# A change to a kernel

A Trainium2 kernel in Tile for eight cores. Each change is traced through the code before it is run; then its result is given, and at the end why.

## The inputs

From the reference program:

~~~python
D_MODEL = 1024
BATCH = 1
SEQ = 512
DEPTH = 2
LRU_WIDTH = D_MODEL // 2
LRU_BLOCKS = 8
LRU_BLOCK = LRU_WIDTH // LRU_BLOCKS
CONV_WIDTH = 4
LRU_C = 8.0
RET_HEADS = 8
RET_DIM = 64
RET_WIDTH = RET_HEADS * RET_DIM
RET_CHUNK = 128
RET_THETA = 10000.0
AB_IN = 2 * LRU_WIDTH + 4 * RET_WIDTH
AB_OUT = LRU_WIDTH + RET_WIDTH
NSA_HEADS = 16
NSA_KV_GROUPS = 4
NSA_HEAD_DIM = 64
NSA_REP = NSA_HEADS // NSA_KV_GROUPS
KV_WIDTH = NSA_KV_GROUPS * NSA_HEAD_DIM
CMP_LEN = 32
CMP_STRIDE = 16
SLC_LEN = 64
SLC_TOPK = 16
WINDOW = 512
NSA_QBLOCK = 32
ROPE_THETA = 500000.0
ROT_DIM = NSA_HEAD_DIM // 4
NSA_IN = NSA_HEADS * NSA_HEAD_DIM + 6 * KV_WIDTH + 3 * NSA_HEADS
FFN_HIDDEN = ((8 * D_MODEL // 3 + 255) // 256) * 256
EPS = 1e-6
NEG = -1e30
BIG = 1e30
N_EVEN = (DEPTH + 1) // 2
N_ODD = DEPTH // 2
kernel_name = 'hybrid_rglru_retention_nsa'
~~~

The reference program's inputs, by name, type and shape, before any split over the cores:

~~~text
x: bfloat16 [1, 512, 1024]
attn_norm: bfloat16 [2, 1024]
ab_w_in: bfloat16 [1, 1024, 3072]
conv_w: bfloat16 [1, 4, 512]
conv_b: bfloat16 [1, 512]
gate_a_w: bfloat16 [1, 8, 64, 64]
gate_a_b: bfloat16 [1, 512]
gate_x_w: bfloat16 [1, 8, 64, 64]
gate_x_b: bfloat16 [1, 512]
lru_lambda: bfloat16 [1, 512]
ab_w_out: bfloat16 [1, 1024, 1024]
nsa_w_in: bfloat16 [1, 1024, 2608]
cmp_pe_k: bfloat16 [1, 32, 64]
cmp_k_w1: bfloat16 [1, 2048, 64]
cmp_k_w2: bfloat16 [1, 64, 64]
cmp_pe_v: bfloat16 [1, 32, 64]
cmp_v_w1: bfloat16 [1, 2048, 64]
cmp_v_w2: bfloat16 [1, 64, 64]
nsa_w_out: bfloat16 [1, 1024, 1024]
ffn_norm: bfloat16 [2, 1024]
ffn_w1: bfloat16 [2, 1024, 2816]
ffn_w3: bfloat16 [2, 1024, 2816]
ffn_w2: bfloat16 [2, 2816, 1024]
final_norm: bfloat16 [1024]
~~~

## The kernel

This version passes the check below.

~~~python
import math
import numpy as np
import ml_dtypes
import concourse.bass as bass
from concourse import mybir
BF = mybir.dt.bfloat16
F32 = mybir.dt.float32
AF = mybir.ActivationFunctionType
OP = mybir.AluOpType
AX = mybir.AxisListType
GROUP = [list(range(8))]
EPS = 1e-6
BIGNEG = -float(2.0 ** 100)
CORES = ("core_a", "core_b", "hbm")
def input_shard_spec():
    return {
        "x": (None, CORES, None),
        "conv_w": (None, None, CORES),
        "conv_b": (None, CORES),
        "gate_a_w": (None, CORES, None, None),
        "gate_a_b": (None, CORES),
        "gate_x_w": (None, CORES, None, None),
        "gate_x_b": (None, CORES),
        "lru_lambda": (None, CORES),
        "ffn_w1": (None, None, CORES),
        "ffn_w3": (None, None, CORES),
    }
def _bf(a):
    return np.ascontiguousarray(a).astype(ml_dtypes.bfloat16)
def _tables():
    t = {}
    t["ident"] = np.eye(128)
    k = np.arange(128)[:, None]
    q = np.arange(128)[None, :]
    t["mask"] = np.where(q <= k, 0.0, BIGNEG)
    pos = np.arange(512)
    end = np.arange(31) * 16 + 31
    mc = np.where(end[None, :] <= pos[:, None], 0.0, BIGNEG)
    t["maskc"] = mc.reshape(4, 128, 31).transpose(1, 0, 2).reshape(128, 124)
    inv = 10000.0 ** (-np.arange(0, 64, 2) / 64.0)
    ang = (pos[:, None] * inv).T
    c = np.concatenate([np.cos(ang), np.cos(ang)], 0)
    s = np.concatenate([np.sin(ang), np.sin(ang)], 0)
    t["rcos"] = np.concatenate([c, c * 0.125], 0)
    t["rsin"] = np.concatenate([s, s * 0.125], 0)
    p = np.zeros((128, 128))
    for b in (0, 64):
        for d in range(32):
            p[b + d + 32, b + d] = -1.0
            p[b + d, b + d + 32] = 1.0
    t["rperm"] = p
    inv = 500000.0 ** (-np.arange(0, 16, 2) / 16.0)
    ang = (pos[:, None] * inv).T
    c = np.concatenate([np.cos(ang), np.cos(ang), np.ones((48, 512))], 0)
    s = np.concatenate([np.sin(ang), np.sin(ang), np.zeros((48, 512))], 0)
    t["ncos"] = np.concatenate([c, c], 0)
    t["nsin"] = np.concatenate([s, s], 0)
    p = np.zeros((128, 128))
    for b in (0, 64):
        for d in range(8):
            p[b + d + 8, b + d] = -1.0
            p[b + d, b + d + 8] = 1.0
    t["nperm"] = p
    q31 = np.ones((128, 1))
    q31[:31] = 0.0
    t["q31"] = np.repeat(q31, 2, 1)
    names = ["ident", "rcos", "rsin", "rperm", "ncos", "nsin", "nperm", "mask", "maskc", "q31"]
    cols, off = {}, 0
    for n in names:
        cols[n] = (off, t[n].shape[1])
        off += t[n].shape[1]
    big = np.concatenate([t[n] for n in names], 1)
    dec = np.zeros((8, 128, 512))
    for h in range(8):
        lg = math.log1p(-(2.0 ** (-5.0 - h)))
        d = np.arange(512)[None, :] - np.arange(128)[:, None]
        dec[h] = np.where(d >= 0, np.exp(np.maximum(d, 0) * lg), 0.0)
    return cols, _bf(big), _bf(dec.reshape(8 * 128, 512))
def kernel(tc, ins, outs):
    nc = tc.nc
    cols, big_np, dec_np = _tables()
    big_d = nc.inline_tensor(big_np, name="const_tables")
    dec_d = nc.inline_tensor(dec_np, name="const_decay")
    nbig = big_np.shape[1]
    out = outs[0]
    def gate(dma, after):
        tc.add_manual_dep(dma.ins, after.ins.name,
                          mybir.DependencyInfo(mybir.DependencyClass.Sync, mybir.DependencyReason.DATA),
                          reason="pace weight loads")
    from contextlib import ExitStack
    with ExitStack() as st:
        W = st.enter_context(tc.sbuf_pool(name="weights", bufs=1))
        T = st.enter_context(tc.sbuf_pool(name="work", bufs=1))
        T2 = st.enter_context(tc.sbuf_pool(name="work2", bufs=2))
        st.enter_context(tc.manual_schedule(engines={mybir.EngineType.Activation, mybir.EngineType.SP, mybir.EngineType.DVE, mybir.EngineType.PE}))
        pid = nc.sync.partition_id()
        xm = T.tile([64, 1024], BF, name="xm")
        nc.sync.dma_start(out=xm[:], in_=ins["x"][0])
        gain_r = W.tile([40, 128], BF, name="gain_r")
        nc.scalar.dma_start(out=gain_r[0:16], in_=ins["attn_norm"].rearrange("l (k p) -> (l k) p", p=128))
        big = W.tile([128, nbig], BF, name="big")
        nc.sync.dma_start(out=big[:, 0:128], in_=big_d[:, 0:128])
        nab = cols["rperm"][0] + 128
        def tab(n):
            o, w = cols[n]
            return big[:, o:o + w]
        ident = tab("ident")
        small = W.tile([128, 16], BF, name="small")
        nc.vector.memset(small[:], 0.0)
        gw = W.tile([128, 128], BF, name="gw")
        nc.vector.memset(gw[:], 0.0)
        nc.scalar.dma_start(out=small[64:128, 6:7], in_=ins["lru_lambda"].rearrange("o c -> c o"), allow_slow_non_contiguous=True)
        wab = W.tile([128, 8, 384], BF, name="wab")
        dec = W.tile([128, 512], BF, name="dec")
        pe_r = W.tile([32, 128], BF, name="pe_r")
        order = [1, 0, 2, 3, 5, 4]
        def load_wab(i):
            eng, p_ = nc.sync, pid
            return eng.dma_start(
                out=wab[:, :, i * 64:(i + 1) * 64],
                in_=ins["ab_w_in"][0, :, bass.ds(p_ * 64 + order[i] * 512, 64)].rearrange("(k p) c -> p k c", p=128))
        for i in range(4):
            load_wab(i)
        nc.scalar.dma_start(out=small[0:64, 0:4], in_=ins["conv_w"][0].rearrange("k c -> c k"), allow_slow_non_contiguous=True)
        nc.scalar.dma_start(out=small[0:64, 4:5], in_=ins["conv_b"].rearrange("o c -> c o"), allow_slow_non_contiguous=True)
        nc.sync.dma_start(out=gw[0:64, 64:128], in_=ins["gate_a_w"][0, 0])
        nc.sync.dma_start(out=gw[0:64, 0:64], in_=ins["gate_x_w"][0, 0])
        nc.sync.dma_start(out=small[64:128, 5:6], in_=ins["gate_a_b"].rearrange("o c -> c o"), allow_slow_non_contiguous=True)
        nc.sync.dma_start(out=small[0:64, 5:6], in_=ins["gate_x_b"].rearrange("o c -> c o"), allow_slow_non_contiguous=True)
        def load_late():
            r = [nc.sync.dma_start(out=big[:, 128:nab], in_=big_d[:, 128:nab]), load_wab(5), load_wab(4)]
            r.append(nc.sync.dma_start(out=dec[:], in_=dec_d[bass.ds(pid * 128, 128), :]))
            nc.sync.dma_start(out=gain_r[16:32], in_=ins["ffn_norm"].rearrange("l (k p) -> (l k) p", p=128))
            nc.sync.dma_start(out=gain_r[32:40], in_=ins["final_norm"].rearrange("(k p) -> k p", p=128))
            nc.sync.dma_start(out=pe_r[:, 0:64], in_=ins["cmp_pe_k"][0])
            nc.sync.dma_start(out=pe_r[:, 64:128], in_=ins["cmp_pe_v"][0])
            return r
        ones = W.tile([128, 128], BF, name="ones")
        nc.vector.memset(ones[:], 1.0)
        avg = W.tile([128, 128], BF, name="avg")
        nc.vector.memset(avg[:], 1.0 / 1024)
        ones_f = W.tile([128, 1], F32, name="ones_f")
        nc.vector.memset(ones_f[:], 1.0)
        eps = W.tile([128, 1], F32, name="eps")
        nc.vector.memset(eps[:], EPS)
        avgf = W.tile([128, 1], F32, name="avgf")
        nc.vector.memset(avgf[:], 1.0 / 128)
        avg64 = W.tile([128, 128], BF, name="avg64")
        nc.vector.memset(avg64[:], 1.0 / 64)
        wos, w1, w3 = {}, {}, {}
        w2 = W.tile([128, 8, 3, 1024], BF, name="w2")
        w2s = [w2, w2]
        wn = W.tile([128, 8, 518], BF, name="wn")
        c1 = W.tile([128, 32, 128], BF, name="c1")
        c2k = W.tile([128, 128], BF, name="c2k")
        nc.vector.memset(c1[:], 0.0)
        nc.vector.memset(c2k[:], 0.0)
        c2v = W.tile([128, 64], BF, name="c2v")
        nc.vector.memset(c2v[:], 0.0)
        hid2 = W.tile([128, 8, 64], BF, name="hid2")
        nc.gpsimd.memset(hid2[:], 0.0)
        def load_wo():
            r = []
            wo = wos[0] = W.tile([128, 8, 1024], BF, tag="wo", name="wo")
            for q in range(4):
                for half in range(2):
                    r.append(nc.sync.dma_start(
                        out=wo[half * 64:half * 64 + 64, 2 * q:2 * q + 2],
                        in_=ins["ab_w_out"][0, half * 512 + q * 128:half * 512 + q * 128 + 128, :].rearrange("(r p) n -> p r n", p=64)))
            return r
        def load_w13(l):
            w1[l] = W.tile([128, 8, 352], BF, tag="w1", name="w1")
            w3[l] = W.tile([128, 8, 352], BF, tag="w3", name="w3")
            return [nc.sync.dma_start(out=w[l][:, 4 * h:4 * h + 4], in_=ins[n][l, 512 * h:512 * h + 512].rearrange("(k p) f -> p k f", p=128))
                    for h in range(2) for w, n in ((w1, "ffn_w1"), (w3, "ffn_w3"))]
        def load_w2(l, j, lo=0, hi=8):
            kk = 96 if j == 2 else 128
            return [nc.sync.dma_start(out=w2s[l][0:kk, c, j], in_=ins["ffn_w2"][l, c * 352 + j * 128:c * 352 + j * 128 + kk, :]) for c in range(lo, hi)]
        src_n = ins["nsa_w_in"][0]
        def re_n(a):
            return a.rearrange("(k p) c -> p k c", p=128)
        def load_wn(js):
            r = []
            g64 = (pid // 2) * 64
            for i, j in ((128, 2), (192, 4), (256, 0), (320, 1), (384, 3), (448, 5)):
                if i in js:
                    r.append(nc.sync.dma_start(out=wn[:, :, i:i + 64], in_=re_n(src_n[:, bass.ds(g64 + (1024 + j * 256), 64)])))
            return r
        def load_wq():
            return [nc.sync.dma_start(out=wn[:, :, 0:128], in_=re_n(src_n[:, bass.ds(pid * 128, 128)])),
                    nc.sync.dma_start(out=wn[:, :, 512:518], in_=re_n(src_n[:, bass.ds(pid * 6 + 2560, 6)]), allow_slow_non_contiguous=True)]
        ntr = cols["mask"][0]
        def load_ntab(i):
            a, b = ((nab, ntr), (ntr, nbig))[i]
            return [nc.sync.dma_start(out=big[:, a:b], in_=big_d[:, a:b])]
        def load_cmp():
            r = []
            for h in range(2):
                r.append(nc.sync.dma_start(out=c1[0:64, 16 * h:16 * h + 16, 0:64], in_=ins["cmp_k_w1"][0, 1024 * h:1024 * h + 1024].rearrange("(l d) e -> d l e", d=64)))
                r.append(nc.sync.dma_start(out=c1[64:128, 16 * h:16 * h + 16, 64:128], in_=ins["cmp_v_w1"][0, 1024 * h:1024 * h + 1024].rearrange("(l d) e -> d l e", d=64)))
            r.append(nc.sync.dma_start(out=c2k[0:64, 0:64], in_=ins["cmp_k_w2"][0]))
            r.append(nc.sync.dma_start(out=c2v[64:128, :], in_=ins["cmp_v_w2"][0]))
            return r
        def load_wno():
            wno = wos[1] = W.tile([128, 8, 1024], BF, tag="wo", name="wno")
            return [nc.sync.dma_start(out=wno[:, 2 * i:2 * i + 2], in_=ins["nsa_w_out"][0, 256 * i:256 * i + 256].rearrange("(r p) n -> p r n", p=128)) for i in range(4)]
        def paced(mm, load):
            for d in load():
                gate(d, mm)
        def prime(func):
            d = T2.tile([1, 1], F32, tag="prime", name="prime")
            nc.scalar.activation(d[:], ones_f[0:1], func)
        def load_wno():
            wno = wos[1] = W.tile([128, 8, 1024], BF, tag="wo", name="wno")
            return [nc.sync.dma_start(out=wno[:, 4 * i:4 * i + 4], in_=ins["nsa_w_out"][0, 512 * i:512 * i + 512].rearrange("(r p) n -> p r n", p=128)) for i in range(2)]
        qq = W.tile([128, 2, 512], BF, name="qq")
        kk = W.tile([128, 2, 512], BF, name="kk")
        kvc = W.tile([128, 512], BF, name="kvc")
        va = W.tile([128, 4, 2, 65], BF, name="va")
        kcp = W.tile([128, 128], BF, name="kcp")
        ge = W.tile([128, 128], BF, name="ge")
        vca = W.tile([128, 65], BF, name="vca")
        gt = W.tile([128, 4, 6], F32, name="gt")
        for t in (qq, kk):
            nc.gpsimd.memset(t[64:128], 0.0)
        pc = W.tile([128, 8, 128], BF, name="pc")
        nc.gpsimd.memset(pc[:], 0.0)
        nc.gpsimd.memset(kcp[:], 0.0)
        nc.gpsimd.memset(ge[:], 0.0)
        nc.gpsimd.memset(vca[:], 0.0)
        nc.gpsimd.memset(vca[0:31, 64:65], 1.0)
        nc.gpsimd.memset(va[:], 1.0)
        hT = T.tile([128, 8, 64], F32, name="hT")
        gT = W.tile([128, 40], F32, name="gT")
        def bcast_t(ap):
            return ap.unsqueeze(2).to_broadcast([128, 8, 64])
        def bcast_k(ap):
            return ap.unsqueeze(1).to_broadcast([128, 8, 64])
        last = {}
        def warm(P, src, n):
            ps = P.tile([128, 512], F32, tag="m", bufs=4, name="warm")
            for i in range(n):
                mm = nc.tensor.matmul(ps[:, 0:src.shape[-1]], ident, src, start=True, stop=True)
            return mm
        class Exchange:
            def __init__(self, gi=None, extra=()):
                self.extra = list(extra)
                self.dsts = []
                if gi is not None:
                    self.dsts = [T.tile([128, 2, 8, 64], BF, tag=f"hall{i}", bufs=2, name=f"hall{i}") for i in range(4)]
                    self.dsts.append(T.tile([128, 8, 64], F32, tag="rall", bufs=2, name="rall"))
                    if gi < 2:
                        self.dsts.append(T.tile([128, 8], F32, tag="rtall", bufs=2, name="rtall"))
                self.all = self.dsts + self.extra
                self.incs = {}
                self.cm = tc.collective(replica_groups=GROUP, shared_outs=[t[:] for t in self.all], sems=len(self.all) + 1)
                self.sent = []
                self.cc = self.cm.__enter__()
            def send(self, dst, src, pattern, repeat=True, view=None, own=False):
                i = [d is dst for d in self.all].index(True)
                kw = {"repeat" if repeat else "rearrange": pattern}
                if own:
                    kw["local_sem"] = self.cc.sems[len(self.all)]
                    self.sent.append(src)
                self.incs[i] = self.cc.remote_dma_broadcast_einops(dst[:] if view is None else view, src, remote_sem=self.cc.sems[i], **kw)
            def wait(self, dst):
                i = [d is dst for d in self.all].index(True)
                self.cc.wait_inc(self.cc.sems[i], self.incs[i], acquire=[dst[:]])
            def close(self):
                if self.sent:
                    n = nc.gpsimd.remote_dma_broadcast_local_sem_inc * len(self.sent)
                    self.cc.wait_inc(self.cc.sems[len(self.all)], n, acquire_for_writing=self.sent, block_collective=True)
                self.cm.__exit__(None, None, None)
        def gather(P, gi, produce, late=None, early=None, ex=None):
            ex = ex or Exchange(gi)
            hall, rall = ex.dsts[:4], ex.dsts[4]
            rtall = ex.dsts[5] if gi < 2 else None
            ps = None
            sqs = []
            def stat(q):
                nonlocal ps
                if q == 0:
                    ps = P.tile([128, 65], F32, tag="S", bufs=4, name="nrm")
                for k in range(2):
                    nc.tensor.matmul(ps[:, 0:64], avg[:], sqs[q][:, k], start=(q == 0 and k == 0), stop=(q == 3 and k == 1), skip_group_check=True)
                if gi < 2:
                    for t in range(2):
                        for k in range(2):
                            nc.tensor.matmul(ps[t * 64:t * 64 + 64, 64:65], sqs[q][:, k], avg[:, 0:1], start=False, stop=(q == 3 and k == 1), skip_group_check=True)
            for q in range(4):
                a, b = 2 * q, 2 * q + 2
                O = produce(q)
                if q:
                    stat(q - 1)
                if gi == 0:
                    nc.vector.tensor_copy(hT[:, a:b], O)
                else:
                    nc.vector.tensor_tensor(hT[:, a:b], hT[:, a:b], O, OP.add)
                hb = T.tile([128, 2, 64], BF, tag=f"hb{q}", name=f"hb{q}")
                nc.vector.tensor_tensor(hb[:], hT[:, a:b], gT[:, gi * 8 + a:gi * 8 + b].unsqueeze(2).to_broadcast([128, 2, 64]), OP.mult)
                ex.send(hall[q], hb[:], "R p k f -> S p k R f", own=True)
                sq = T.tile([128, 2, 64], BF, tag=f"sq{q}", name=f"sq{q}")
                nc.scalar.activation(sq[:], hT[:, a:b], AF.Square)
                sqs.append(sq)
            stat(3)
            ex.wait(hall[0])
            if early:
                early(hall)
            w = 65 if gi < 2 else 64
            rstd = T.tile([128, 65], F32, tag="rstd", name="rstd")
            rec = nc.scalar.activation(rstd[:, 0:w], ps[:, 0:w], AF.Abs_reciprocal_sqrt, bias=eps[:])
            if late and gi:
                paced(rec, late)
            ex.send(rall, rstd[:, 0:64], "R p f -> S p R f")
            if gi < 2:
                ex.send(rtall, rstd[:, 64:65], "R p f -> S p R f", view=rtall[:].unsqueeze(2))
            if gi == 0:
                paced(warm(P, hb[:].rearrange("p k t -> p (k t)"), 14), late)
            for t in ex.dsts[1:]:
                ex.wait(t)
            ex.close()
            last["rt"] = rtall
            return hall, rall[:].rearrange("p a b -> p (a b)")
        def hk(hall, k):
            return hall[k // 2][:, k % 2]
        def tok_scale():
            rt = T.tile([128, 4], F32, tag="rt", bufs=2, name="rt")
            for i in range(2):
                nc.vector.tensor_copy(rt[i * 64:i * 64 + 64], last["rt"][i * 64:i * 64 + 64, i::2])
            return rt
        def alltoall(ex, dst, src):
            ex.send(dst, src[:], "R p S f -> S p R f", False)
            ex.wait(dst)
        class Ffn:
            chunks = ((0, 128), (1, 128), (2, 96))
            def __init__(self, P, l):
                self.P, self.l, self.AB = P, l, {}
            def mms(self, hall, j, ks):
                if j not in self.AB:
                    self.AB[j] = [self.P.tile([128, 512], F32, tag="m", bufs=4, name=n) for n in "AB"]
                m = self.chunks[j][1]
                for ps, w in zip(self.AB[j], (w1[self.l], w3[self.l])):
                    for k in ks:
                        nc.tensor.matmul(ps[0:m, :], w[:, k, j * 128:j * 128 + m], hk(hall, k), start=(k == 0), stop=(k == 7))
            def early(self, hall):
                self.mms(hall, 0, range(2))
                self.mms(hall, 1, range(2))
        def ffn(P, f, hall, rall, pace={}, nxt=None):
            l = f.l
            prime(AF.Silu)
            hrs = [T.tile([128, 8, 64], BF, tag=f"hr{j}", bufs=2, name=f"hr{j}") for j in range(3)]
            ex = Exchange(nxt, hrs)
            for j, m in f.chunks:
                f.mms(hall, j, range(2, 8) if j < 2 else range(8))
                A, B = f.AB[j]
                s1 = T2.tile([128, 512], F32, tag="s1", name="s1")
                nc.vector.tensor_tensor(s1[0:m], A[0:m, :], rall[0:m], OP.mult)
                s2 = T2.tile([128, 512], F32, tag="silu", name="silu")
                nc.scalar.activation(s2[0:m], s1[0:m], AF.Silu)
                nc.vector.tensor_tensor(s2[0:m], s2[0:m], rall[0:m], OP.mult)
                hid = hid2 if j == 2 else T.tile([128, 8, 64], BF, tag=f"hid{j}", name=f"hid{j}")
                op = nc.vector.tensor_tensor(hid[0:m].rearrange("p s t -> p (s t)"), s2[0:m], B[0:m, :], OP.mult)
                if ("hid", j) in pace:
                    paced(op, pace["hid", j])
                ex.send(hrs[j], hid[:], "R p S f -> S p R f", False)
            prime(AF.Abs_reciprocal_sqrt)
            for j in range(3):
                ex.wait(hrs[j])
            if nxt is None:
                ex.close()
            O = quarters(P)
            def mm2(j, kk, ms):
                for m in ms:
                    for c in range(8):
                        mm = nc.tensor.matmul(O[m // 2][:, m % 2], w2s[l][0:kk, c, j, m * 128:m * 128 + 128], hrs[j][0:kk, c],
                                              start=(j == 0 and c == 0 and m % 2 == 0), stop=(j == 2 and c == 7), skip_group_check=True)
            def produce(q):
                if q == 0:
                    mm2(0, 128, range(8))
                    mm2(1, 128, range(8))
                mm2(2, 96, range(2 * q, 2 * q + 2))
                return O[q][:]
            return produce, ex
        def quarters(P):
            return [P.tile([128, 2, 64], F32, tag="S", bufs=4, name=f"O{i}") for i in range(3)] + [
                P.tile([128, 2, 64], F32, tag="S", bufs=4, name="O3")]
        def out_proj(P, recv, w, load=None):
            O = quarters(P)
            def produce(q):
                for m in range(2 * q, 2 * q + 2):
                    for c in range(8):
                        nc.tensor.matmul(O[m // 2][:, m % 2], w[:, c, m * 128:m * 128 + 128], recv[:, c, :], start=(c == 0), stop=(c == 7))
                return O[q][:]
            return produce
        prime(AF.Abs_reciprocal_sqrt)
        with tc.psum_pool(name="p0", bufs=1) as P:
            gp = P.tile([128, 40], BF, tag="m", bufs=4, name="gp")
            nc.tensor.transpose(gp[:, 0:16], gain_r[0:16], ident[0:16, 0:16])
            nc.vector.tensor_copy(gT[:, 0:16], gp[:, 0:16])
            def produce(q):
                xT = P.tile([128, 2, 64], BF, tag="m", bufs=4, name=f"xT{q}")
                for k in range(2):
                    nc.tensor.transpose(xT[:, k], xm[:, (2 * q + k) * 128:(2 * q + k) * 128 + 128], ident[0:64, 0:64])
                return xT[:]
            hall, rall = gather(P, 0, produce, lambda: load_late() + load_wo() + load_w13(0) + load_w2(0, 0, 0, 5))
        sm = W.tile([128, 12], F32, name="sm")
        lam = slice(64, 128)
        nlam, alam, e1, l1, sp, cneg, cpos = (sm[lam, i:i + 1] for i in range(7))
        hb = sm[:, 7:8]
        sf = W.tile([128, 16], F32, name="sf")
        nc.vector.tensor_copy(sf[:], small[:])
        nc.vector.tensor_scalar(hb, sf[:, 5:6], 0.5, None, OP.mult)
        nc.vector.tensor_scalar(nlam, small[lam, 6:7], -1.0, None, OP.mult)
        nc.vector.tensor_tensor(alam, nlam, small[lam, 6:7], OP.min)
        nc.vector.tensor_scalar(sp, nlam, 0.0, None, OP.max)
        nc.scalar.activation(e1, alam, AF.Exp)
        nc.scalar.activation(l1, e1, AF.Ln, bias=1.0)
        prime(AF.Exp)
        dg = W.tile([128, 4, 128], BF, name="dg")
        for k in range(4):
            nc.gpsimd.tensor_scalar(dg[:, k], ident, sf[:, k:k + 1], None, OP.mult)
        abr = T.tile([128, 8, 64], BF, tag="rcv", name="rcv")
        ex = Exchange(2, [abr])
        with tc.psum_pool(name="pab", bufs=1) as P, tc.sbuf_pool(name="ab", bufs=1) as B:
            xyp = B.tile([128, 516], BF, name="xyp")
            nc.gpsimd.memset(xyp[:, 0:3], 0.0)
            xc = B.tile([128, 512], BF, name="xc")
            nc.gpsimd.memset(xc[:], 0.0)
            pA = P.tile([128, 512], F32, name="pA")
            pB = P.tile([128, 512], F32, name="pB")
            pC = P.tile([128, 512], F32, name="pC")
            pV = P.tile([128, 4, 64], F32, name="pV")
            def proj(i, ps, ks=range(8)):
                for k in ks:
                    nc.tensor.matmul(ps[:], wab[:, k, i * 128:i * 128 + 128], hk(hall, k), start=(k == 0), stop=(k == 7))
            sr = B.tile([128, 512], F32, name="sr")
            nc.gpsimd.tensor_tensor(sr[:], tab("rsin"), rall, OP.mult)
            proj(0, pA, range(2))
            proj(1, pB, range(2))
            proj(0, pA, range(2, 8))
            nc.vector.tensor_tensor(xyp[:, 3:515], pA[:], rall, OP.mult)
            gz = B.tile([128, 512], F32, name="gz")[64:128]
            yb = xyp[64:128, 3:515]
            nc.gpsimd.tensor_tensor(gz[:], yb, yb, OP.mult)
            nc.gpsimd.tensor_scalar(gz[:], gz[:], 0.044715, 1.0, OP.mult, OP.add)
            nc.gpsimd.tensor_tensor(gz[:], gz[:], yb, OP.mult)
            cr = B.tile([128, 512], F32, name="cr")
            nc.vector.tensor_tensor(cr[:], tab("rcos"), rall, OP.mult)
            proj(1, pB, range(2, 8))
            t1 = B.tile([128, 512], BF, name="t1")
            nc.vector.tensor_tensor(t1[:], pB[:], cr[:], OP.mult)
            t2 = B.tile([128, 512], BF, name="t2")
            nc.vector.tensor_tensor(t2[:], pB[:], sr[:], OP.mult)
            wvm = W.tile([128, 8], F32, name="wvm")
            nc.vector.tensor_reduce(wvm[:], wab[:, :, 320:384], AX.X, OP.add)
            nc.vector.tensor_scalar(wvm[:], wvm[:], 1.0 / 64, None, OP.mult)
            wv = W.tile([128, 8, 64], BF, name="wv")
            nc.gpsimd.tensor_tensor(wv[:], wab[:, :, 320:384], wvm[:].unsqueeze(2).to_broadcast([128, 8, 64]), OP.subtract)
            pD = P.tile([128, 512], F32, tag="s2", name="pD")
            for k in range(4):
                nc.tensor.matmul(pD[:], dg[:, k], xyp[:, k:k + 512], start=(k == 0), stop=(k == 3))
            nc.scalar.activation(xc[0:64], pD[0:64, :], AF.Identity, bias=sf[0:64, 4:5])
            proj(2, pC, range(4))
            pG = P.tile([128, 512], F32, tag="s2", name="pG")
            nc.tensor.matmul(pG[:], gw[:], xc[:], start=True, stop=True)
            nc.vector.tensor_tensor(sp, sp, l1, OP.add)
            nc.vector.tensor_scalar(cneg, sp, -4.0, None, OP.mult)
            nc.vector.tensor_scalar(cpos, sp, 2.0, None, OP.mult)
            rt = tok_scale()
            proj(2, pC, range(4, 8))
            pR = P.tile([128, 512], F32, tag="s0", name="pR")
            nc.tensor.matmul(pR[:], ident, t1[:], start=True, stop=False)
            nc.tensor.matmul(pR[:], tab("rperm"), t2[:], start=False, stop=True)
            th = B.tile([128, 512], F32, name="th")
            nc.scalar.activation(th[:], pG[:], AF.Tanh, bias=hb, scale=0.5)
            qr = B.tile([64, 512], BF, name="qr")
            kr = B.tile([64, 512], BF, name="kr")
            gs = B.tile([64, 512], F32, name="gs")
            tt = B.tile([128, 512], F32, name="tt")[64:128]
            ix = B.tile([64, 512], F32, name="ix")
            n1 = B.tile([64, 512], F32, name="n1")
            thg = B.tile([64, 512], F32, name="thg")
            aa = B.tile([64, 512], F32, name="aa")
            nc.scalar.activation(tt[:], th[64:128], AF.Tanh, bias=cpos, scale=cpos)
            nc.scalar.activation(aa[:], th[64:128], AF.Exp, bias=cneg, scale=cneg)
            nc.vector.scalar_tensor_tensor(ix[:], th[0:64], 1.0, xc[0:64], OP.add, OP.mult)
            nc.vector.tensor_copy(kr[:], pR[64:128, :])
            nc.scalar.activation(qr[:], pR[0:64, :], AF.Copy)
            nc.vector.tensor_tensor(gs[:], pC[0:64, :], rall[0:64], OP.mult)
            nc.vector.tensor_scalar(tt[:], tt[:], 1e-24, None, OP.max)
            nc.vector.tensor_tensor(ix[:], ix[:], tt[:], OP.mult)
            nc.scalar.activation(gz[:], gz[:], AF.Tanh, scale=math.sqrt(2.0 / math.pi))
            nc.scalar.activation(thg[:], gs[:], AF.Tanh, scale=0.5)
            prime(AF.Abs_reciprocal_sqrt)
            nc.scalar.activation(n1[:], tt[:], AF.Abs_reciprocal_sqrt, scale=16.0)
            gel = B.tile([64, 512], BF, name="gel")
            nc.vector.scalar_tensor_tensor(gel[:], gz[:], 1.0, yb, OP.add, OP.mult)
            pO = P.tile([128, 4, 64], F32, name="pO")
            vb = B.tile([128, 4, 64], BF, name="vb")
            sds = []
            for J in range(4):
                n = 512 - 128 * J
                if J == 2:
                    for b in range(4):
                        for k in range(8):
                            nc.tensor.matmul(pV[:, b], hk(hall, k)[:, 2 * b:2 * b + 2, :].rearrange("p a t -> p (a t)"), wv[:, k], start=(k == 0), stop=(k == 7))
                pS = P.tile([128, 512], F32, tag=f"s{(J + 1) % 3}", name="pS")
                nc.tensor.matmul(pS[:, 0:n], kr[:, J * 128:J * 128 + 128], qr[:, J * 128:512], start=True, stop=True)
                sd = B.tile([128, n], BF, name=f"sd{J}")
                nc.vector.tensor_tensor(sd[:, 0:n], pS[:, 0:n], dec[:, 0:n], OP.mult)
                sds.append(sd)
            nc.vector.tensor_tensor(vb[:], pV[:], rt[:].unsqueeze(2).to_broadcast([128, 4, 64]), OP.mult)
            for I in range(4):
                for J in range(I + 1):
                    nc.tensor.matmul(pO[:, I], sds[J][:, (I - J) * 128:(I - J) * 128 + 128], vb[:, J], start=(J == 0), stop=(J == I))
            osq = B.tile([128, 4, 64], F32, name="osq")
            nc.scalar.activation(osq[:], pO[:], AF.Square)
            sg = thg
            nc.gpsimd.tensor_scalar(sg[:], thg[:], 0.5, 0.5, OP.mult, OP.add)
            nc.gpsimd.tensor_tensor(sg[:], sg[:], gs[:], OP.mult)
            hh = B.tile([64, 512], F32, name="hh")
            nc.vector.scalar_tensor_tensor(n1[:], aa[:], 1.0, n1[:], OP.add, OP.mult)
            nc.vector.tensor_tensor(ix[:], ix[:], n1[:], OP.mult)
            gv = B.tile([128, 4], F32, name="gv")
            nc.vector.tensor_reduce(gv[:], osq[:], AX.X, OP.add)
            nc.vector.tensor_tensor_scan(hh[:], aa[:], ix[:], 0.0, OP.mult, OP.add)
            nc.scalar.activation(gv[:], gv[:], AF.Abs_reciprocal_sqrt, bias=eps[:], scale=1.0 / 64)
            on = B.tile([128, 4, 64], BF, name="on")
            nc.vector.tensor_tensor(on[:], pO[:], gv[:].unsqueeze(2).to_broadcast([128, 4, 64]), OP.mult)
            pT = P.tile([64, 512], BF, tag="s2", name="pT")
            for b in range(4):
                nc.tensor.transpose(pT[:, b * 128:b * 128 + 128], on[:, b], ident)
            pW = P.tile([128, 512], F32, tag="s1", name="pW")
            for i in range(10):
                nc.tensor.matmul(pW[:, 0:256], ident, on[:].rearrange("p a b -> p (a b)"), start=True, stop=True)
            ab = B.tile([128, 8, 64], BF, name="ab")
            nc.vector.tensor_tensor(ab[0:64].rearrange("p a b -> p (a b)"), hh[:], gel[:], OP.mult)
            fin = nc.vector.tensor_tensor(ab[64:128].rearrange("p a b -> p (a b)"), pT[:], sg[:], OP.mult)
            paced(fin, lambda: load_w2(0, 0, 5, 8))
            alltoall(ex, abr, ab)
            gp2 = P.tile([128, 40], BF, tag="s0", name="gp2")
            nc.tensor.transpose(gp2[:], gain_r[:], ident[0:40, 0:40])
            nc.vector.tensor_copy(gT[:, 16:40], gp2[:, 16:40])
        P = st.enter_context(tc.psum_pool(name="main", bufs=1))
        f0 = Ffn(P, 0)
        hall, rall = gather(P, 2, out_proj(P, abr, wos[0]), lambda: load_w2(0, 1) + load_w2(0, 2, 0, 2), f0.early, ex)
        prod, ex = ffn(P, f0, hall, rall, {
            ("hid", 0): lambda: load_w2(0, 2, 2, 8),
            ("hid", 2): lambda: load_wq() + load_wn((128, 192)) + load_ntab(0) + load_ntab(1),
        }, nxt=1)
        def bank(n):
            return P.tile([128, 512], F32, tag="m", bufs=4, name=n)
        pnsa = {}
        def nproj(hall, n, ks):
            if n not in pnsa:
                pnsa[n] = bank(n)
            c = {"pQ": 0, "pK": 128, "pKV": 256}[n]
            for k in ks:
                nc.tensor.matmul(pnsa[n][:], wn[:, k, c:c + 128], hk(hall, k), start=(k == 0), stop=(k == 7))
        def nsa_early(hall):
            nproj(hall, "pQ", range(2))
            nproj(hall, "pK", range(2))
        hall, rall = gather(P, 1, prod, lambda: load_wn((256, 320)) + load_cmp() + load_wn((384, 448)) + load_wno() + load_w13(1) + load_w2(1, 0) + load_w2(1, 1, 0, 4), nsa_early, ex)
        prime(AF.Exp)
        orc = T.tile([128, 8, 64], BF, tag="rcv", name="rcv")
        ex = Exchange(3, [orc])
        with tc.sbuf_pool(name="nsa", bufs=1) as B:
            if True:
                cr = B.tile([128, 512], F32, name="ncr")
                nc.vector.tensor_tensor(cr[:], tab("ncos"), rall, OP.mult)
                sr = B.tile([128, 512], F32, name="nsr")
                nc.gpsimd.tensor_tensor(sr[:], tab("nsin"), rall, OP.mult)
                rt = tok_scale()
                rth = B.tile([128, 4], F32, name="rth")
                nc.vector.tensor_scalar(rth[:], rt[:], 0.5, None, OP.mult)
                pQ, pK = pnsa["pQ"], pnsa["pK"]
                def rot_mul(src):
                    a1 = B.tile([128, 512], BF, tag="a1", bufs=2, name="a1")
                    a2 = B.tile([128, 512], BF, tag="a2", bufs=2, name="a2")
                    nc.vector.tensor_tensor(a1[:], src[:], cr[:], OP.mult)
                    nc.vector.tensor_tensor(a2[:], src[:], sr[:], OP.mult)
                    return a1, a2
                def rot_add(a, dst, sc):
                    pp = P.tile([128, 512], F32, tag="S", bufs=4, name="rp")
                    nc.tensor.matmul(pp[:], ident, a[0][:], start=True, stop=False)
                    nc.tensor.matmul(pp[:], tab("nperm"), a[1][:], start=False, stop=True)
                    def evac(h):
                        nc.scalar.activation(dst[0:64, h], pp[64 * h:64 * h + 64, :], AF.Copy, scale=sc)
                    evac(0)
                    return evac
                nproj(hall, "pQ", range(2, 8))
                aq = rot_mul(pQ)
                nproj(hall, "pK", range(2, 8))
                ak = rot_mul(pK)
                pT = P.tile([128, 32], BF, tag="S", bufs=4, name="pT")
                nc.tensor.transpose(pT[:], pe_r[:], ident[0:32, 0:32])
                peT = B.tile([128, 32], BF, name="peT")
                nc.scalar.activation(peT[:], pT[:], AF.Copy)
                nproj(hall, "pKV", range(2))
                evq = rot_add(aq, qq, 0.125)
                nproj(hall, "pKV", range(2, 4))
                evk = rot_add(ak, kk, 1.0)
                evk(1)
                nproj(hall, "pKV", range(4, 8))
                pKV, pCb = pnsa["pKV"], bank("pCb")
                def comp_in():
                    nc.vector.tensor_tensor(kvc[:], pKV[:], rall, OP.mult)
                    evq(1)
                def values_in(b):
                    pv = P.tile([128, 134], F32, tag="S", bufs=4, name="pv")
                    for k in range(8):
                        nc.tensor.matmul(pv[:], hk(hall, k)[:, 2 * b:2 * b + 2, :].rearrange("p a t -> p (a t)"), wn[:, k, 384:518], start=(k == 0), stop=(k == 7))
                    nc.scalar.activation(va[:, b, :, 0:64], pv[:, 0:128].rearrange("p (a c) -> p a c", a=2), AF.Copy, scale=rt[:, b:b + 1])
                    nc.scalar.activation(gt[:, b], pv[:, 128:134], AF.Tanh, scale=rth[:, b:b + 1])
                    if b == 3:
                        nc.gpsimd.tensor_scalar(gt[:], gt[:], 0.5, 0.5, OP.mult, OP.add)
                        nc.gpsimd.tensor_tensor(gt[:, 0, 0:6:3], gt[:, 0, 0:6:3], tab("q31"), OP.mult)
                y, z, cb = (B.tile([128, w_], F32, name=n_) for n_, w_ in (("cy", 31), ("cz", 31), ("cb", 1)))
                k1, k2 = (B.tile([128, 31], BF, name=n_) for n_ in ("k1", "k2"))
                pCm, pKc, pVc, pKp, pBias = (pCb[:, a_:b_] for a_, b_ in ((0, 31), (64, 95), (128, 192), (192, 223), (256, 257)))
                def cmp_a():
                    for l in range(32):
                        nc.tensor.matmul(pCm, c1[:, l], kvc[:, l:l + 481:16], start=(l == 0), stop=(l == 31))
                def cmp_p():
                    for l in range(32):
                        nc.tensor.matmul(pBias, c1[:, l], peT[:, l:l + 1], start=(l == 0), stop=(l == 31))
                def cmp_b():
                    nc.vector.tensor_copy(cb[:], pBias)
                    nc.scalar.activation(y[:], pCm, AF.Identity, bias=cb[:])
                    nc.gpsimd.tensor_tensor(z[:], y[:], y[:], OP.mult)
                    nc.gpsimd.tensor_scalar(z[:], z[:], 0.044715, 1.0, OP.mult, OP.add)
                    nc.gpsimd.tensor_tensor(z[:], z[:], y[:], OP.mult)
                    nc.gpsimd.tensor_scalar(y[:], y[:], 0.5, None, OP.mult)
                def cmp_c():
                    nc.scalar.activation(z[:], z[:], AF.Tanh, scale=math.sqrt(2.0 / math.pi))
                    nc.gpsimd.tensor_scalar(z[:], z[:], 1.0, None, OP.add)
                    nc.gpsimd.tensor_tensor(ge[:, 0:31], z[:], y[:], OP.mult)
                def cmp_m():
                    nc.tensor.matmul(pKc, c2k[:], ge[:, 0:31], start=True, stop=True)
                    nc.tensor.matmul(pVc, ge[:], c2v[:], start=True, stop=True)
                def cmp_d():
                    nc.vector.tensor_tensor(k1[:], pKc, tab("ncos")[:, 31:512:16], OP.mult)
                    nc.vector.tensor_tensor(k2[:], pKc, tab("nsin")[:, 31:512:16], OP.mult)
                    nc.vector.tensor_copy(vca[:, 0:64], pVc)
                def cmp_n():
                    nc.tensor.matmul(pKp, ident, k1[:], start=True, stop=False)
                    nc.tensor.matmul(pKp, tab("nperm"), k2[:], start=False, stop=True)
                def cmp_e():
                    nc.vector.tensor_copy(kcp[:, 0:31], pKp)
                nmc = B.tile([128, 8], F32, name="nmc")
                ec = B.tile([128, 8, 31], F32, name="ec")
                ptc = B.tile([128, 8, 128], BF, name="ptc")
                cs = {}
                def cat_a():
                    pSc = cs["S"] = P.tile([128, 8, 31], F32, tag="S", bufs=4, name="pSc")
                    for h in range(2):
                        for I in range(4):
                            i = h * 4 + I
                            nc.tensor.matmul(pSc[:, i], qq[:, h, I * 128:I * 128 + 128], kcp[:, 0:31], start=True, stop=False)
                            nc.tensor.matmul(pSc[:, i], ident, tab("maskc")[:, I * 31:I * 31 + 31], start=False, stop=True)
                    nc.vector.tensor_reduce(nmc[:], pSc[:], AX.X, OP.max, negate=True)
                    nc.vector.tensor_tensor(ec[:], pSc[:], nmc[:].unsqueeze(2).to_broadcast([128, 8, 31]), OP.add)
                    nc.scalar.activation(pc[:, :, 0:31], ec[:], AF.Exp)
                def cat_b():
                    pTc = P.tile([128, 8, 128], BF, tag="S", bufs=4, name="pTc")
                    for i in range(8):
                        nc.tensor.transpose(pTc[:, i], pc[:, i], ident)
                    nc.scalar.activation(ptc[:, 0:4], pTc[:, 0:4], AF.Copy)
                    nc.vector.tensor_copy(ptc[:, 4:8], pTc[:, 4:8])
                def cat_c():
                    for h in range(2):
                        for I in range(4):
                            nc.tensor.matmul(acc_at(I, h * 3), ptc[:, h * 4 + I], vca[:], start=True, stop=True)
                acc = [None] * 4
                def acc_at(I, i):
                    if acc[I] is None:
                        acc[I] = bank(f"acc{I}")
                    return acc[I][:, i * 65:i * 65 + 65]
                ps_, pts = {}, {}
                base = (0, 1, 3, 6)
                def score(u, I):
                    h, br = u // 2, u % 2
                    n = (I + 1) * 128
                    pS = P.tile([128, 512], F32, tag="S", bufs=4, name="pSx")
                    nc.tensor.matmul(pS[:, 0:n], qq[:, h, I * 128:I * 128 + 128], kk[:, br, 0:n], start=True, stop=False)
                    nc.tensor.matmul(pS[:, n - 128:n], ident, tab("mask"), start=False, stop=True)
                    nm = B.tile([128, 1], F32, tag="nm", bufs=8, name="nm")
                    nc.vector.tensor_reduce(nm[:], pS[:, 0:n], AX.X, OP.max, negate=True)
                    pb = ps_[u, I] = B.tile([128, n], BF, tag=f"pb{I}", bufs=2, name=f"pb{I}")
                    nc.scalar.activation(pb[:], pS[:, 0:n], AF.Exp, bias=nm[:])
                def turn(u, g):
                    if u not in pts:
                        pts[u] = B.tile([128, 10, 128], BF, tag="pt", bufs=3, name="pt")
                    blocks = [(I, J) for I in ((0, 1), (2,), (3,))[g] for J in range(I + 1)]
                    pt = P.tile([128, 4, 128], BF, tag="S", bufs=4, name="turned")
                    for i, (I, J) in enumerate(blocks):
                        nc.tensor.transpose(pt[:, i], ps_[u, I][:, J * 128:J * 128 + 128], ident)
                    n, o = len(blocks), base[blocks[0][0]]
                    if g < 2:
                        nc.vector.tensor_copy(pts[u][:, o:o + n], pt[:, 0:n])
                    else:
                        nc.scalar.activation(pts[u][:, o:o + n], pt[:, 0:n], AF.Copy)
                def value(u, I):
                    h, br = u // 2, u % 2
                    for J in range(I + 1):
                        nc.tensor.matmul(acc_at(I, h * 3 + 1 + br), pts[u][:, base[I] + J], va[:, J, br], start=(J == 0), stop=(J == I))
                plan = {}
                def at(step, f, *args):
                    plan.setdefault(step, []).append(lambda: f(*args))
                for u in range(4):
                    for I in range(4):
                        at(4 * u + I, score, u, I)
                    for g, d in ((0, 4), (1, 5), (2, 6)) if u < 3 else ((0, 4), (1, 4), (2, 4)):
                        at(4 * u + d, turn, u, g)
                    for I, d in ((0, 6), (1, 6), (2, 7), (3, 8)) if u < 3 else ((0, 5), (1, 5), (2, 5), (3, 5)):
                        at(13 if I == 3 and u < 2 else 4 * u + d, value, u, I)
                for b in range(4):
                    at(b + 1, values_in, b)
                for i, f in ((0, comp_in), (1, cmp_p), (2, cmp_a), (4, cmp_b), (6, cmp_c), (8, cmp_m), (9, cmp_d), (11, cmp_n), (12, cmp_e), (13, cat_a), (15, cat_b), (16, cat_c)):
                    at(i, f)
                for step in sorted(plan):
                    for f in plan[step]:
                        f()
                oT = B.tile([128, 8, 64], BF, name="oT")
                rl = B.tile([128, 4, 6], F32, name="rl")
                for I in range(3):
                    nc.vector.reciprocal(rl[:, I], acc[I][:, 64:64 + 65 * 6:65])
                nc.vector.tensor_tensor(rl[:, 0:3], rl[:, 0:3], gt[:, 0:3], OP.mult)
                pW = P.tile([128, 512], F32, tag="S", bufs=4, name="pW")
                for i in range(4):
                    nc.tensor.matmul(pW[:], ident, pts[3][:, 6:10].rearrange("p a b -> p (a b)"), start=True, stop=True)
                for I in range(4):
                    if I == 2:
                        nc.vector.reciprocal(rl[:, 3], acc[3][:, 64:64 + 65 * 6:65])
                        nc.vector.tensor_tensor(rl[:, 3], rl[:, 3], gt[:, 3], OP.mult)
                    ot = B.tile([128, 3, 2, 64], BF, name=f"ot{I}")
                    nc.vector.tensor_tensor(ot[:].rearrange("p b h d -> p h b d"),
                                            acc[I][:, 0:390].rearrange("p (h b d) -> p h b d", h=2, b=3)[:, :, :, 0:64],
                                            rl[:, I].rearrange("p (h b) -> p h b", h=2).unsqueeze(3).to_broadcast([128, 2, 3, 64]), OP.mult)
                    pOT = P.tile([128, 128], F32, tag="S", bufs=4, name="pOT")
                    for b in range(3):
                        nc.tensor.matmul(pOT[:], ot[:, b].rearrange("p h d -> p (h d)"), ident, start=(b == 0), stop=(b == 2))
                    for i in range(0 if I < 3 else 6):
                        nc.tensor.matmul(pW[:, 0:384], ident, ot[:].rearrange("p b h d -> p (b h d)"), start=True, stop=True)
                    nc.scalar.activation(oT[:, 2 * I:2 * I + 2].rearrange("p a b -> p (a b)"), pOT[:], AF.Copy)
                prime(AF.Abs_reciprocal_sqrt)
                alltoall(ex, orc, oT)
        f1 = Ffn(P, 1)
        hall, rall = gather(P, 3, out_proj(P, orc, wos[1]), lambda: load_w2(1, 1, 4, 8) + load_w2(1, 2), f1.early, ex)
        if True:
            prod, _ = ffn(P, f1, hall, rall)
            pF = P.tile([128, 4, 128], BF, tag="m", bufs=4, name="pF")
            sqs, hgs = [], []
            Os = [prod(q) for q in range(4)]
            for q in range(4):
                a, b = 2 * q, 2 * q + 2
                nc.vector.tensor_tensor(hT[:, a:b], hT[:, a:b], Os[q], OP.add)
                if q == 0:
                    ps = P.tile([128, 1], F32, tag="S", bufs=4, name="nrm")
                sq = T.tile([128, 2, 64], BF, tag=f"sq{q}", name=f"sq{q}")
                nc.scalar.activation(sq[:], hT[:, a:b], AF.Square)
                hg = T.tile([128, 2, 64], BF, tag=f"hb{q}", name=f"hb{q}")
                nc.gpsimd.tensor_tensor(hg[:], hT[:, a:b], gT[:, 32 + a:32 + b].unsqueeze(2).to_broadcast([128, 2, 64]), OP.mult)
                hf = q // 2
                for t in range(2):
                    for k in range(2):
                        nc.tensor.matmul(ps[t * 64:t * 64 + 64], sq[:, k], avg[:, 0:1], start=(q == 0 and k == 0), stop=(q == 3 and k == 1), skip_group_check=True)
                for k in range(2):
                    nc.tensor.transpose(pF[hf * 64:hf * 64 + 64, 2 * (q % 2) + k], hg[:, k], ident)
            rstd = T.tile([128, 1], F32, name="rstdf")
            nc.scalar.activation(rstd[:], ps[:], AF.Abs_reciprocal_sqrt, bias=eps[:])
            ofs = [T.tile([128, 256], BF, name=f"of{i}") for i in range(2)]
            oalls = [T.tile([128, 8, 256], BF, name=f"oall{i}") for i in range(2)]
            with tc.collective(replica_groups=GROUP, shared_outs=[t[:] for t in oalls], sems=2) as cc:
                incs = []
                for i in range(2):
                    nc.vector.tensor_scalar(ofs[i][:], pF[:, 2 * i:2 * i + 2].rearrange("p a b -> p (a b)"), rstd[:], None, OP.mult)
                    incs.append(cc.remote_dma_broadcast_einops(oalls[i][:], ofs[i][:], remote_sem=cc.sems[i], repeat="R p f -> S p R f"))
                for i in range(2):
                    cc.wait_inc(cc.sems[i], incs[i], acquire=[oalls[i][:]])
            for i in range(2):
                for hf in range(2):
                    eng = nc.sync if hf == 0 else nc.scalar
                    eng.dma_start(out=out[0, :, hf * 512 + i * 256:hf * 512 + i * 256 + 256].rearrange("(r t) c -> t r c", t=64),
                                  in_=oalls[i][hf * 64:hf * 64 + 64])
~~~

## The check

Each version is built for the chip and then run in the instruction-level simulator with its race detector on. The run must end, and the outputs must be finite and agree with the reference within bounds. A version can fail by a data race, a semaphore race, a deadlock, NaN or inf, wrong values, a read of memory that it has not written, or a refusal by the build. The simulator fills memory that was never written with NaN and refuses most reads of bytes that still belong to an earlier tile. Tile gives a tile its slot at its first write; tiles of one tag take their slots in the order in which the code first writes them, while other ready work may be reordered; a deadlock over slots is found when the kernel is built. The race detector takes semaphore waits and drains, with what follows from them, as order. Queue order serves between TensorE's matmuls and transposes, except in the row-tile case below; on another engine it does not order a compute instruction's write after an earlier compute instruction's read, whatever the distance. It also counts as data races, when nothing orders them, two engines on one PSUM bank and 32-partition quadrant, reads included; two matmuls from different row tiles of one tiling mode into one bank and quadrant; and two Pool instructions in which different Q7 cores both read or both write the same 16 partitions, the cores being counted from each operand's start partition. A wait on an engine's compute instruction covers its earlier compute instructions. Most reads of SBUF or PSUM bytes last written under another tensor's name are refused, padding included.

## Change 1, to the kernel above

~~~diff
--- before.py
+++ after.py
@@ -315,7 +315,7 @@
             if gi < 2:
                 ex.send(rtall, rstd[:, 64:65], "R p f -> S p R f", view=rtall[:].unsqueeze(2))
             if gi == 0:
-                paced(warm(P, hb[:].rearrange("p k t -> p (k t)"), 14), late)
+                warm(P, hb[:].rearrange("p k t -> p (k t)"), 14)
             for t in ex.dsts[1:]:
                 ex.wait(t)
             ex.close()
@@ -402,7 +402,7 @@
                 for k in range(2):
                     nc.tensor.transpose(xT[:, k], xm[:, (2 * q + k) * 128:(2 * q + k) * 128 + 128], ident[0:64, 0:64])
                 return xT[:]
-            hall, rall = gather(P, 0, produce, lambda: load_late() + load_wo() + load_w13(0) + load_w2(0, 0, 0, 5))
+            hall, rall = gather(P, 0, produce)
         sm = W.tile([128, 12], F32, name="sm")
         lam = slice(64, 128)
         nlam, alam, e1, l1, sp, cneg, cpos = (sm[lam, i:i + 1] for i in range(7))
@@ -432,12 +432,12 @@
             pV = P.tile([128, 4, 64], F32, name="pV")
             def proj(i, ps, ks=range(8)):
                 for k in ks:
-                    nc.tensor.matmul(ps[:], wab[:, k, i * 128:i * 128 + 128], hk(hall, k), start=(k == 0), stop=(k == 7))
+                    mm = nc.tensor.matmul(ps[:], wab[:, k, i * 128:i * 128 + 128], hk(hall, k), start=(k == 0), stop=(k == 7))
+                return mm
+            paced(proj(0, pA, range(1)), lambda: load_late() + load_wo() + load_w13(0) + load_w2(0, 0, 0, 5))
             sr = B.tile([128, 512], F32, name="sr")
             nc.gpsimd.tensor_tensor(sr[:], tab("rsin"), rall, OP.mult)
-            proj(0, pA, range(2))
-            proj(1, pB, range(2))
-            proj(0, pA, range(2, 8))
+            proj(0, pA, range(1, 8))
             nc.vector.tensor_tensor(xyp[:, 3:515], pA[:], rall, OP.mult)
             gz = B.tile([128, 512], F32, name="gz")[64:128]
             yb = xyp[64:128, 3:515]
@@ -446,7 +446,7 @@
             nc.gpsimd.tensor_tensor(gz[:], gz[:], yb, OP.mult)
             cr = B.tile([128, 512], F32, name="cr")
             nc.vector.tensor_tensor(cr[:], tab("rcos"), rall, OP.mult)
-            proj(1, pB, range(2, 8))
+            proj(1, pB)
             t1 = B.tile([128, 512], BF, name="t1")
             nc.vector.tensor_tensor(t1[:], pB[:], cr[:], OP.mult)
             t2 = B.tile([128, 512], BF, name="t2")
@@ -476,7 +476,7 @@
             qr = B.tile([64, 512], BF, name="qr")
             kr = B.tile([64, 512], BF, name="kr")
             gs = B.tile([64, 512], F32, name="gs")
-            tt = B.tile([128, 512], F32, name="tt")[64:128]
+            tt = B.tile([64, 512], F32, name="tt")
             ix = B.tile([64, 512], F32, name="ix")
             n1 = B.tile([64, 512], F32, name="n1")
             thg = B.tile([64, 512], F32, name="thg")
@@ -487,14 +487,15 @@
             nc.vector.tensor_copy(kr[:], pR[64:128, :])
             nc.scalar.activation(qr[:], pR[0:64, :], AF.Copy)
             nc.vector.tensor_tensor(gs[:], pC[0:64, :], rall[0:64], OP.mult)
-            nc.vector.tensor_scalar(tt[:], tt[:], 1e-24, None, OP.max)
-            nc.vector.tensor_tensor(ix[:], ix[:], tt[:], OP.mult)
+            nc.gpsimd.tensor_scalar(tt[:], tt[:], 1e-24, None, OP.max)
+            nc.gpsimd.tensor_tensor(ix[:], ix[:], tt[:], OP.mult)
             nc.scalar.activation(gz[:], gz[:], AF.Tanh, scale=math.sqrt(2.0 / math.pi))
             nc.scalar.activation(thg[:], gs[:], AF.Tanh, scale=0.5)
             prime(AF.Abs_reciprocal_sqrt)
             nc.scalar.activation(n1[:], tt[:], AF.Abs_reciprocal_sqrt, scale=16.0)
             gel = B.tile([64, 512], BF, name="gel")
-            nc.vector.scalar_tensor_tensor(gel[:], gz[:], 1.0, yb, OP.add, OP.mult)
+            nc.gpsimd.tensor_scalar(gz[:], gz[:], 1.0, None, OP.add)
+            nc.gpsimd.tensor_tensor(gel[:], gz[:], yb, OP.mult)
             pO = P.tile([128, 4, 64], F32, name="pO")
             vb = B.tile([128, 4, 64], BF, name="vb")
             sds = []
@@ -513,6 +514,9 @@
             for I in range(4):
                 for J in range(I + 1):
                     nc.tensor.matmul(pO[:, I], sds[J][:, (I - J) * 128:(I - J) * 128 + 128], vb[:, J], start=(J == 0), stop=(J == I))
+            pW = P.tile([128, 512], F32, tag="s1", name="pW")
+            for i in range(4):
+                nc.tensor.matmul(pW[:], ident, sds[0][:], start=True, stop=True)
             osq = B.tile([128, 4, 64], F32, name="osq")
             nc.scalar.activation(osq[:], pO[:], AF.Square)
             sg = thg
@@ -530,7 +534,6 @@
             pT = P.tile([64, 512], BF, tag="s2", name="pT")
             for b in range(4):
                 nc.tensor.transpose(pT[:, b * 128:b * 128 + 128], on[:, b], ident)
-            pW = P.tile([128, 512], F32, tag="s1", name="pW")
             for i in range(10):
                 nc.tensor.matmul(pW[:, 0:256], ident, on[:].rearrange("p a b -> p (a b)"), start=True, stop=True)
             ab = B.tile([128, 8, 64], BF, name="ab")
~~~

### Trace

1. The hunks, in order.
 - `gather`: for `gi == 0`, `warm` stays on tag "m", but the `paced(..., late)` around it goes.
 - `gather(P, 0, produce)`: no `late` argument.
 - `proj` returns its last matmul. `proj(0, pA, range(1))` now paces the load list; pA then takes k 1..7 and pB takes k 0..7 in one run.
 - `tt` becomes a [64, 512] tile on partitions 0-63, where it was the upper half of a [128, 512] tile.
 - The `tt` max, the `ix * tt` product and the `gel` computation move from DVE to Pool; gel is split in two.
 - `pW` (tag "s1") is created earlier, with four 512-column matmuls from `sds[0]`.
 - The old `pW` line is removed; its ten matmuls remain.

2. Is `late=None` safe in `gather`? The one remaining use is `if late and gi:`, which is false for gi 0. `warm` returns a matmul that nobody takes. Its tile was unread before too, since `paced` only named the instruction. Closed.

3. Does every loaded buffer still get written before its first read? The list covers `big[:, 128:nab]`, wab blocks 5 and 4, `dec`, `gain_r[16:40]`, `pe_r`, `wo`, `w1`/`w3` for l=0, and w2 chunks 0 to 4 of j=0. The new call sits before `sr = B.tile(...)`.
 - The first read of `rsin` is the `sr` multiply, next in program order. `rcos` follows in `cr`, `rperm` in pR.
 - `wab[:, :, 320:384]` is first read by the `wvm` reduce, and columns 256:384 by `proj(2, ...)`. Both come later.
 - `dec` is first read for J=0; `gain_r[16:40]` by `gp2`; `pe_r` in the nsa part; `wos[0]` in `gather(P, 2, ...)`, after the dictionary entry exists.
 - The p0 code reads only `gain_r[0:16]` and `ident`, which is `big[:, 0:128]`; both are loaded earlier.

 Every reader follows its writer in program order, so the tracked dependency carries a wait.

4. Can the gated loads deadlock? Each SP DMA waits on the k=0 matmul of pA. That matmul needs `hall[0]`, already waited for in `gather`, and `wab[:, 0, 0:128]`, from `load_wab(0)` and `load_wab(1)`. Those were issued earlier on SP without a gate. On PE, the next matmuls k=1..7 use the same wab columns. DVE evacuates pA before reaching `cr`, which needs the table DMA. Pool's `sr` waits on that DMA too, but the k=0 matmul depends on neither `sr` nor `cr`. The chain is matmul, SP, tables, then `sr` and `cr`: no cycle. The loads now fall inside the collective opened by `Exchange(2, [abr])`, but they touch neither its destinations nor its semaphores.

5. Are the accumulations intact? pA: k=0 has start, k=1..6 neither flag, k=7 stop. pB: start at k=0, stop at k=7. The two are separate 2 KiB tiles, hence separate banks, so neither clears the other's bits. `mm` is bound on every call, since no range is empty. Closed.

6. Tiles allocated late: `wo`, `w1` and `w3` in pool W now first get slots after pool B opens. `wvm` and `wv` are also W tiles made inside B, so a W slot after B's opening is an address like any other, and the sizes are unchanged. For tag "wo", `wo` is still written before `wno`.

7. `tt` on partitions 0-63: ACT writes it from `th[64:128]` with `cpos` at `sm[64:128]`, so input and pointer start together. `n1` then reads `tt` at 0. The free size is still 2 KiB per partition. All 64 rows by 512 columns are written by the Tanh before Pool touches them. Closed.

8. Pool legality: `tt`, `ix`, `gz`, `yb` and `gel` are all in SBUF, so the Trainium skill's rule that GpSimd cannot touch PSUM is not met. `gz` is fp32, `yb` and `gel` bf16, and add, mult and max are elementwise. The `gel` instruction reads at partition 64 and writes at 0. With cores counted from each operand's start, core 0 reads 64-79 and writes 0-15, up to core 3 with 112-127 and 48-63.

9. Do different Q7 cores meet on the same bytes? The earlier Pool writes of `gz` start at 64, so core 0 has 64-79 there as well; the new `+ 1.0` does the same, and so does the read in `gel`. The `yb` reads all start at 64. The full-height memset of `xyp` covers columns 0:3, outside 3:515. `tt`, `ix` and `gel` start at 0 with cores 0-3. The Trainium skill warns that consecutive Pool instructions are no barrier between cores; here, of what Pool wrote, each core reads only what it wrote itself, `gz` then `gel`, `tt` then `ix`, and the tracked dependency carries a wait.

10. Cross-engine order: ACT's Tanh on `gz` precedes Pool's add; DVE's `ix` precedes Pool's product, which precedes DVE's `ix * n1`; Pool's `tt` max precedes ACT's `n1`; `gel` precedes DVE's `ab[0:64]`. Each is a tracked tile dependency between engines. Could in-order Pool work hold up something it needs? `gz + 1` needs ACT's Tanh, and `sg` needs `thg` and `gs`; ACT and DVE reach those without `gel`. ACT's `n1` needs `tt` alone, whose source is `th`. No cycle. Values: (gz + 1) * yb equals the old fused form, apart from fp32 rounding.

11. `pW` early: tag "s1" is used by pS for J=0, pS for J=3, then `pW`. The first matmul of `pW` waits for the DVE read of pS at J=3; that read makes `sds[3]`, which pO's I=3 row already needed. `sds[0]` is [128, 512], fully written since n=512. Output is 512 fp32, one bank. ACT's read of pO and DVE's read for `on` are in pO's bank, not s1's. The later ten matmuls write the same tile from PE in queue order, and pT is in s2. Banks: pA, pB, pC, pV, pO, s0, s1, s2 make eight, as before. Nobody reads pW.

12. Weighing: no step leaves a fault. The riskiest new access is Pool's `nc.gpsimd.tensor_tensor(gel[:], gz[:], yb, OP.mult)`, with inputs at 64 and output at 0. It is closed by the tracked dependency of `gel` on Pool's `+ 1.0` write of `gz` just before it, which carries a wait; `gz = B.tile([128, 512], F32, name="gz")[64:128]` only keeps every Pool access of `gz` on the same cores. The second is the delayed table load, closed by the paced call standing before `sr`. The forecast is that the version passes.

Verdict before the run: it passes the check (chance of passing: 85 in 100).

### Result

The version passed the check.

## Why change 1 passed

A near version read memory that it had not written, or went out of bounds:

~~~text
concourse.bass_interp.WorkerFailure: Worker process crashed during simulation: 1 (exit code 1), 3 (exit code 1), 5 (exit code 1), 7 (exit code 1), 8 (exit code 1)
Worker 1 raised RuntimeError: Attempt to read data for sbuf tensor big_111 (id: 8) accessed memory that's uninitialized
(The other workers' errors are in this exception's `raised`, and on stderr.)
~~~

From that version to this one:

~~~diff
--- before.py
+++ after.py
@@ -435,7 +435,7 @@
                     mm = nc.tensor.matmul(ps[:], wab[:, k, i * 128:i * 128 + 128], hk(hall, k), start=(k == 0), stop=(k == 7))
                 return mm
+            paced(proj(0, pA, range(1)), lambda: load_late() + load_wo() + load_w13(0) + load_w2(0, 0, 0, 5))
             sr = B.tile([128, 512], F32, name="sr")
             nc.gpsimd.tensor_tensor(sr[:], tab("rsin"), rall, OP.mult)
-            paced(proj(0, pA, range(1)), lambda: load_late() + load_wo() + load_w13(0) + load_w2(0, 0, 0, 5))
             proj(0, pA, range(1, 8))
             nc.vector.tensor_tensor(xyp[:, 3:515], pA[:], rall, OP.mult)
~~~

The likeliest break was the table load that moved out of `gather` into the projection block. `load_late` writes `big[:, 128:nab]`, which holds `rcos`, `rsin` and `rperm`; before it, only `big[:, 0:128]` is loaded. The first reader is `nc.gpsimd.tensor_tensor(sr[:], tab("rsin"), rall, OP.mult)`. In this version the `paced(proj(0, pA, range(1)), ...)` line stands above it, so the DMA is the earlier access in program order and Tile makes the multiply wait for it.

The near version differs only in placing that same line after the `sr` multiply. Its run stopped with "Attempt to read data for sbuf tensor big_111 ... uninitialized". The message names the tensor but not the instruction; the reader must be the `sr` multiply, the only read of those columns that the moved line passes. With the load traced later, the read has no writer to wait for.

The deciding rule comes from the code and from Tile's dependency tracking: a read waits only for writes traced before it. The gate adds no cycle, because the k=0 matmul needs `hall[0]` and wab columns 0:128, not the tables. In the kernel before the change the same load was traced inside `gather`, before `sr`.

On a chip. No chip run of this version is shown, and a pass in the simulator leaves that open.

The trace in hindsight. The deciding step is 3: it placed the paced call before `sr` and `rsin` as the first reader, which is exactly what the near version reverses. Step 4 says `hall[0]` was "already waited for in `gather`". By default `wait_inc` executes nothing and holds no engine; it declares the count, and the k=0 matmul's own read of `hall[0]` waits for it. The same step's "Each SP DMA waits on the k=0 matmul of pA" is too wide: `paced` gates only the DMAs that the list returns, and `load_late` leaves its two `gain_r` and two `pe_r` DMAs out of `r`, so they carry no gate and only follow gated ones on SP. The absence of a cycle still holds.

The pass settles, for the simulator, the doubts on late slots in step 6, on Pool cores for `gz` and `gel` in step 9, and on the early `pW` in step 11. Step 12 ranked the table load second, behind `gel`, though the near version shows it failing once it is traced after `sr`. No step rested on left-out lines.

To carry over. When a load is moved later to be paced by another instruction, find the first read of every range it writes and check that the load is traced before that read; Tile orders a read only after writes already traced.
